# Hybrid SSM and attention layer followed by a routed mixture of experts

A Trainium2 kernel in raw Bass, and a series of changes to it. Each change is traced through the code, then its result is given.

The kernel handles 256 tokens with one instruction program per engine, ordered against one another by semaphore counts. State-space and attention stages use the eight PSUM banks in turn and leave their sum in `acc`; DVE then fixes each token's slot per expert and the number of passes, and adds a shared expert to `acc`. The 64 experts run in eight batches of eight, four pairs to a batch: PE gathers tokens through `Pm`, runs `up`, `turn` and `down` for each pair, and combines the results in `ps[6]` and `ps[7]`, from which DVE adds them into `acc`. SP streams expert weights into four slots of `ring`, pair `p` taking slots `2 * (p % 2)` and the next, and holds each reload on `up_done` and `down_done`. Experts with more than 64 tokens are covered by repeated passes, up to four.

## The inputs

The reference program's inputs, by name, type and shape:

~~~text
x: float32 [1, 256, 1024]
g_mix: float32 [1, 1024]
w_in: float32 [1, 1024, 2048]
lam_re: float32 [1, 32, 64]
lam_im: float32 [1, 32, 64]
b_re: float32 [1, 32, 64, 16]
b_im: float32 [1, 32, 64, 16]
c_re: float32 [1, 32, 16, 64]
c_im: float32 [1, 32, 16, 64]
d_skip: float32 [1, 512]
log_step: float32 [1, 32]
w_glu: float32 [1, 512, 512]
b_glu: float32 [1, 512]
g_q: float32 [1, 64]
g_k: float32 [1, 64]
g_out_ssm: float32 [1, 512]
g_out_att: float32 [1, 512]
w_out: float32 [1, 1024, 1024]
g_ffn: float32 [1, 1024]
w_router: float32 [1, 1024, 64]
router_bias: float32 [1, 64]
e_w1: float32 [1, 64, 1024, 256]
e_w3: float32 [1, 64, 1024, 256]
e_w2: float32 [1, 64, 256, 1024]
s_w1: float32 [1, 1024, 256]
s_w3: float32 [1, 1024, 256]
s_w2: float32 [1, 256, 1024]
~~~

## The kernel

This version passes the check below. Parts that the changes do not touch are left out, as marked.

~~~python
from contextlib import ExitStack
import numpy as np
import concourse.bass as bass
from concourse import mybir
FP32 = mybir.dt.float32
BF16 = mybir.dt.bfloat16
I32 = mybir.dt.int32
ALU = mybir.AluOpType
ACT = mybir.ActivationFunctionType
AX = mybir.AxisListType
D = 1024
T = 256
DS = 512
KT = D // 128
G, P, H = 32, 64, 16
PR = G // 2
L = 8
C = T // L
NH, DH = 8, 64
E, TOPK, NG, GE, TOPG = 64, 8, 8, 8, 4
F = 256
SLOTS = 64
EB = 8
NB = E // EB
NPAIR = EB // 2
EPS = 1e-6
ROUTED_SCALE = 2.5
BIG = 3.0e38
TWO_PI = 2 * np.pi
PI_DOWN = 3.1415925
ROUND_MAGIC = 12582912.0
RSQRT_MAGIC = 1597463007.0
def two_pi_parts():
    parts, rest = [], TWO_PI
    for bits in (10, 10, 24):
        scale = 2.0 ** (bits - 1 - np.floor(np.log2(abs(rest))))
        part = float(np.round(rest * scale) / scale)
        parts.append(float(np.float32(part)))
        rest -= parts[-1]
    return parts
def build(nc, I, out):
    ctx = ExitStack()
    with ctx:
        def sb(name, words, dt=FP32, parts=128):
            return ctx.enter_context(nc.sbuf_tensor(name, [parts, words], dt))
        def sem(name):
            return ctx.enter_context(nc.semaphore(name))
        SLOT_W = 3 * 2048
# ... lines 49 to 57 left out
        ps = [ctx.enter_context(nc.psum_tensor(f"bank{i}", [128, 512], FP32)) for i in range(8)]
        taken = {}
        def piece(region, words, size):
            at = taken.get(words, 0)
            taken[words] = at + size
            assert at + size <= region.shape[1], (words, at + size)
            return region[:, at:at + size]
# ... lines 65 to 72 left out
        U = piece(ring, "s5", G * C)
        UV = U.rearrange("p (g c) -> p g c", g=G)
# ... lines 75 to 78 left out
        PW = [par(9 * PR).rearrange("p (k r) -> p k r", k=9) for _ in range(2)]
# ... lines 80 to 119 left out
        PG = reg_d[:, 512:1536].rearrange("p (a e s) -> p a e s", a=2, e=EB)
# ... lines 121 to 160 left out
        PADE = E + EB
# ... lines 162 to 164 left out
        taken["small"] += 1
        mx = sm(2)
        gsum = sm(2)
        pos_b, gate_b = sm(2 * EB), sm(2 * EB)
        pos_b, gate_b = (w.rearrange("p (a e) -> p a e", a=2) for w in (pos_b, gate_b))
        names = """x_in gm_in params_in gains_in b_in c_in wu_in wq_in wk_in wv_in wo_in glu_in sh_in wr_in bias_in
        ident_ready negtri_ready iota_ready trib_ready onesb_ready lower_ready
        ones_ready ssx_ready xs_ready xT_even xT_odd xt_done spread_ready par_t_done par_evac ct_evac
        step_ready a_ready th_ready exps_ready u_done u_evac U_ready qk_done qk_evac qk_normed
        v_done v_evac gq_ready qkT_done qkT_act qkT_dve
        Et_ready Bbar_ready G_ready E_done E_act E_dve K_done K_evac diag_ready T_zero T_dma V_done S_ready
        z_done zc_ready e_ready ln_ready sp_ready L_ready zi_done w_ready wm_ready pv_done pv_act
        y5_done y5_gelu ytok_ready yT_done yT_act yT_dve zg_done sig_ready sqs_ready ys_ready sso_done sso_evac
        opa_done ops_done h_ready ssh_ready hs_ready hT_done hT_act hT_dve p1_ready rest_ready p2_ready
        parts_ready lg_done scores_ready mask_ready pos_done route_ready pbuilt
        slots_chain pos_moved dve_chain pool_chain sh_up sh_silu sh_act sh_T sh_actT shd_done shared_added
        gath_done xa xd gt_done gm_act gm_dve up_done silu_done act_ready t_done actT_ready down_done ya yd
        comb_mm comb_done out_done""".split()
        S = {n: sem(n) for n in names}
        w13_in = [sem(f"w13_in{s}") for s in range(4)]
        w2_in = [sem(f"w2_in{s}") for s in range(4)]
        def chunked(ap):
            return ap.rearrange("p (c q a) -> p a q c", q=4, a=2)
        block = ctx.enter_context(nc.Block())
        @block.sync
        def _(sp):
# ... lines 191 to 220 left out
            sp.dma_start(w_glu, I["w_glu"].rearrange("o (k p) n -> p (o k) n", k=4)).then_inc(S["glu_in"], 16)
            sp.wait_ge(S["T_zero"], 1)
            sp.wait_ge(S["diag_ready"], 1)
            for j in range(L):
                sp.dma_start(TmV[16 * j:16 * j + 16, :, 16 * j:128], Kv[:, :, 0:128 - 16 * j]).then_inc(S["T_dma"], 16)
            sp.wait_ge(S["v_done"], 2)
            for w, n in enumerate(("s_w1", "s_w3")):
                sp.dma_start(sh13[:, w], I[n].rearrange("o (p k) f -> (o p) k f", k=KT)).then_inc(S["sh_in"], 16)
            sp.dma_start(sh2, I["s_w2"].rearrange("o (p j) n -> (o p) j n", j=2)).then_inc(S["sh_in"], 16)
            w1v = I["e_w1"].rearrange("o e (p k) f -> (o e) p k f", k=KT)
            w3v = I["e_w3"].rearrange("o e (p k) f -> (o e) p k f", k=KT)
            w2v = I["e_w2"].rearrange("o e (p j) n -> (o e) p j n", j=2)
            def load_pair(b, p, n=None):
                if n is not None:
                    sp.wait_ge(S["up_done"], n - 1)
                for i in range(2):
                    s = 2 * (p % 2) + i
                    e = b * EB + (2 * p + i)
                    sp.dma_start(slot13[s][:, 0], w1v[bass.ds(e, 1)].rearrange("o p k f -> (o p) k f")).then_inc(w13_in[s], 16)
                    sp.dma_start(slot13[s][:, 1], w3v[bass.ds(e, 1)].rearrange("o p k f -> (o p) k f")).then_inc(w13_in[s], 16)
                if n is not None:
                    sp.wait_ge(S["down_done"], n - 1)
                for i in range(2):
                    s = 2 * (p % 2) + i
                    e = b * EB + (2 * p + i)
                    sp.dma_start(slot2[s], w2v[bass.ds(e, 1)].rearrange("o p j n -> (o p) j n")).then_inc(w2_in[s], 16)
            sp.wait_ge(S["y5_done"], 2)
            load_pair(0, 0)
            load_pair(0, 1)
            sp.wait_ge(S["zg_done"], 4)
            sp.dma_start(w_rt, I["w_router"].rearrange("o (p k) e -> (o p) k e", k=KT)).then_inc(S["wr_in"], 16)
            sp.dma_start(bias_bc, I["router_bias"].to_broadcast([128, E])).then_inc(S["bias_in"], 16)
            with sp.Fori(0, NB - 1) as b:
                for p, nb in ((2, b), (3, b), (0, b + 1), (1, b + 1)):
                    load_pair(nb, p, nb * NPAIR + p)
            for p in (2, 3):
                load_pair(NB - 1, p, (NB - 1) * NPAIR + p)
            sp.wait_ge(S["route_ready"], 1)
            n_pass = sp.value_load(passes[0:1, :], min_val=1, max_val=4)
            with sp.If(n_pass > 1):
                with sp.Fori(1, n_pass) as r:
                    with sp.Fori(0, NB) as b:
                        for p in range(NPAIR):
                            load_pair(b, p, (r * NB + b) * NPAIR + p)
            sp.wait_ge(S["comb_done"], n_pass * (NB * 4))
            ov = out.rearrange("o (c q a) d -> q c (o a d)", q=4, a=2)
            for q in range(4):
                sp.dma_start(ov[q], acc[32 * q:32 * q + 32, :]).then_inc(S["out_done"], 16)
            sp.wait_ge(S["out_done"], 64)
        @block.gpsimd
        def _(pool):
            n = [0]
            def step(ins):
                n[0] += 1
                ins.then_inc(S["pool_chain"], 1)
                pool.wait_ge(S["pool_chain"], n[0])
            step(nc.gpsimd.memset(ident[:, :], 0.0))
            nc.gpsimd.affine_select(out=ident[:, :], in_=ident[:, :], compare_op=ALU.not_equal, fill=1.0,
# ... lines 279 to 285 left out
            def causal(buf, done):
                d = buf.rearrange("p (b t) -> p b t", b=3)[:, 0::2, :]
                nc.gpsimd.affine_select(out=d, in_=d, compare_op=ALU.is_gt, fill=0.0, base=0,
                                        pattern=[[0, 2], [1, 128]], channel_multiplier=-1).then_inc(S[done], 1)
# ... lines 290 to 308 left out
        def _(pe):
            def mm(out_, lhsT, rhs, start=True, stop=True, **kw):
                return nc.tensor.matmul(out_, lhsT, rhs, start=start, stop=stop, **kw)
# ... lines 312 to 345 left out
            for n in range(8):
                if n >= 2:
                    pe.wait_ge(S["E_act" if n % 2 == 0 else "E_dve"], n // 2)
                for m in range(4):
                    r, i = (4 * n + m) // 2, m % 2
                    last = nc.tensor.transpose(ps[n % 2][:, 128 * m:128 * m + 128],
                                               Et[i][:, 128 * r:128 * r + 128], ident[:, :])
                last.then_inc(S["E_done"], 1)
            pe.wait_ge(S["Bbar_ready"], 1)
            pe.wait_ge(S["G_ready"], 1)
            for n in range(8):
                if n < 2:
                    pe.wait_ge(S["E_act" if n % 2 == 0 else "E_dve"], 4)
                else:
                    pe.wait_ge(S["K_evac"], n - 1)
                for m in range(4):
                    r, rows = 4 * (n // 2) + m, slice(64 * (n % 2), 64 * (n % 2) + 64)
                    for i in range(2):
                        last = mm(ps[n % 2][0:16, 128 * m:128 * m + 128], Bbar[i][rows, r, :],
                                  GmV[i][rows, r, 0:8, :], i == 0, i == 1)
                last.then_inc(S["K_done"], 1)
            pe.wait_ge(S["K_evac"], 8)
            pe.wait_ge(S["U_ready"], 1)
            for i in range(2):
                for g in range(G):
                    r, s0 = g // 2, 64 * (g % 2)
# ... lines 372 to 386 left out
            def scores_of(h):
                m, rows = h // 2, slice(64 * (h % 2), 64 * (h % 2) + 64)
                z = ps[2 + h % 4]
                if h >= 4:
                    pe.wait_ge(S["w_ready"], h - 3)
                mm(z[:, 0:256], kT[rows, m, 0:128], qT[rows, m, :], True, False, skip_group_check=True)
                mm(z[:, 256:384], kT[rows, m, 128:256], qT[rows, m, 128:256], False, False,
                   skip_group_check=True).then_inc(S["z_done"], 1)
            def add_logs(h):
                z, Lm = ps[2 + h % 4], attL[h % 2]
                pe.wait_ge(S["L_ready"], h + 1)
                mm(z[:, 0:256], negtri[:, :], Lm[:, 0:256], False, False, skip_group_check=True)
                mm(z[:, 128:256], negones[:, :], Lm[:, 256:384], False, False, skip_group_check=True)
                mm(z[:, 256:384], negtri[:, :], Lm[:, 256:384], False, True, skip_group_check=True).then_inc(S["zi_done"], 1)
            def values_of(h):
                m, rows = h // 2, slice(64 * (h % 2), 64 * (h % 2) + 64)
                o = ps[6 + m % 2]
                if h % 2 == 0 and h >= 4:
                    pe.wait_ge(S["pv_act"], m - 1)
                pe.wait_ge(S["wm_ready"], h + 1)
                mm(o[rows, 0:256], v[:, 0, DH * h:DH * h + DH], attW[h % 2][:, 0:256], True, False, skip_group_check=True)
                last = mm(o[rows, 128:256], v[:, 1, DH * h:DH * h + DH], attW[h % 2][:, 256:384], False, True, skip_group_check=True)
                last.then_inc(S["pv_done"], 1)
            pe.wait_ge(S["qkT_act"], 2)
# ... lines 411 to 419 left out
                    if h + 2 < NH:
                        scores_of(h + 2)
                if h >= 1:
                    values_of(h - 1)
            pe.wait_ge(S["S_ready"], 1)
            pe.wait_ge(S["T_dma"], L * 16)
            Sr, Si = (scan_t[n].rearrange("p (r c) -> p r c", r=PR) for n in (4, 5))
            for g in range(G):
                r, rows = g // 2, slice(64 * (g % 2), 64 * (g % 2) + 64)
                o = ps[g % 2][:, C * r:C * r + C]
                mm(o, GmV[0][rows, r, 1:9, :], Sr[rows, r, :], True, False)
                mm(o, GmV[1][rows, r, 1:9, :], Si[rows, r, :], False, False)
                last = mm(o, TmV[:, g, :], UV[:, g, :], False, True)
                if g >= G - 2:
                    last.then_inc(S["y5_done"], 1)
            pe.wait_ge(S["pv_act"], 4)
            for a in range(2):
                for m in range(4):
                    last = mm(ps[7][:, 2 + a:3 + a], sqa[:, m, 128 * a:128 * a + 128], ones_col, m == 0, m == 3)
            last.then_inc(S["sso_done"], 1)
            pe.wait_ge(S["wo_in"], 16)
            for a in range(2):
                for hf in range(2):
                    for k in range(4):
                        last = mm(ps[2 + 2 * a + hf][:, :], mixT[:, 4 + k, 128 * a:128 * a + 128],
                                  w_out[:, 4 + k, 512 * hf:512 * hf + 512], k == 0, k == 3)
                    last.then_inc(S["opa_done"], 1)
            pe.wait_ge(S["ytok_ready"], 1)
# ... lines 448 to 491 left out
            for a in range(2):
                for k in range(KT):
                    last = mm(ps[a][:, :], hn2T[:, k, 128 * a:128 * a + 128], sh13[:, :, k, :], k == 0, k == KT - 1)
                last.then_inc(S["sh_up"], 1)
            pe.wait_ge(S["mask_ready"], 1)
            pe.wait_ge(S["trib_ready"], 1)
# ... lines 498 to 503 left out
            for a in range(2):
                pe.wait_ge(S["sh_act"], a + 1)
                av = act_o[a].rearrange("p (m j) -> p j m", j=2)
                for j in range(2):
                    last = nc.tensor.transpose(ps[4 + a][:, 128 * j:128 * j + 128], av[:, j, :], ident[:, :])
                last.then_inc(S["sh_T"], 1)
            for a in range(2):
                pe.wait_ge(S["sh_actT"], a + 1)
                if a:
                    pe.wait_ge(S["shared_added"], 2)
                for hf in range(2):
                    for j in range(2):
                        last = mm(ps[2 + hf][:, :], actT[a][:, j, :], sh2[:, j, 512 * hf:512 * hf + 512], j == 0, j == 1)
                    last.then_inc(S["shd_done"], 1)
            pe.wait_ge(S["shared_added"], 4)
            pe.wait_ge(S["route_ready"], 1)
            def up(it, p):
                for i in range(2):
                    pe.wait_ge(w13_in[2 * (p % 2) + i], (it * 2 + (p // 2 + 1)) * 32)
                for k in range(KT):
                    for i in range(2):
                        e = 2 * p + i
                        last = mm(ps[p % 2][64 * i:64 * i + 64, :], xTg[:, k, SLOTS * e:SLOTS * e + SLOTS],
                                  slot13[2 * (p % 2) + i][:, :, k, :], k == 0, k == KT - 1)
                last.then_inc(S["up_done"], 1)
            def turn(it, p):
                n = it * NPAIR + p
                pe.wait_ge(S["act_ready"], n + 1)
                av = act_o[p % 2].rearrange("p (m j) -> p j m", j=2)
                for j in range(2):
                    last = nc.tensor.transpose(ps[4 + p % 2][:, 128 * j:128 * j + 128], av[:, j, :], ident[:, :])
                last.then_inc(S["t_done"], 1)
            def down(it, p):
                n = it * NPAIR + p
                pe.wait_ge(S["actT_ready"], n + 1)
                for i in range(2):
                    pe.wait_ge(w2_in[2 * (p % 2) + i], (it * 2 + (p // 2 + 1)) * 16)
                pe.wait_ge(S["ya"], n)
                pe.wait_ge(S["yd"], n)
                for hf in range(2):
                    for j in range(2):
                        for i in range(2):
                            last = mm(ps[2 + hf][64 * i:64 * i + 64, :], actT[p % 2][:, j, 64 * i:64 * i + 64],
                                      slot2[2 * (p % 2) + i][:, j, 512 * hf:512 * hf + 512], j == 0, j == 1)
                last.then_inc(S["down_done"], 1)
            def batch(r, b):
                it = r * NB + b
                pe.wait_ge(S["pbuilt"], r * (NB + 1) + b + 1)
                pe.wait_ge(S["comb_done"], it * 4)
                for k in range(KT):
                    if k >= 2:
                        pe.wait_ge(S["xa" if k % 2 == 0 else "xd"], it * 4 + k // 2)
                    for a in range(2):
                        for n in range(3):
                            last = mm(ps[6 + k % 2][:, :], parts[n][:, a, k, :], Pm[:, a], a + n == 0, a + n == 3)
                    last.then_inc(S["gath_done"], 1)
                for a in range(2):
                    pe.wait_ge(S["xa" if a == 0 else "xd"], it * 4 + 4)
                    for n in range(NPAIR):
                        last = nc.tensor.transpose(ps[6 + a][:, 128 * n:128 * n + 128],
                                                   PG[:, a, 2 * n:2 * n + 2, :], ident[:, :])
                    last.then_inc(S["gt_done"], 1)
                up(it, 0)
                up(it, 1)
                turn(it, 0)
                up(it, 2)
                down(it, 0)
                turn(it, 1)
                up(it, 3)
                down(it, 1)
                turn(it, 2)
                turn(it, 3)
                down(it, 2)
                down(it, 3)
                pe.wait_ge(S["gm_act"], it + 1)
                pe.wait_ge(S["gm_dve"], it + 1)
                pe.wait_ge(S["ya"], it * NPAIR + NPAIR)
                pe.wait_ge(S["yd"], it * NPAIR + NPAIR)
                for c in range(4):
                    a, hf = c // 2, c % 2
                    if c >= 2:
                        pe.wait_ge(S["comb_done"], it * 4 + (c - 1))
                    for n in range(NPAIR):
                        last = mm(ps[6 + c % 2][:, :], GmT[:, n, a, :], ysb[:, n, 512 * hf:512 * hf + 512], n == 0, n == NPAIR - 1)
                    last.then_inc(S["comb_mm"], 1)
            with pe.Fori(0, NB) as b:
                batch(0, b)
            n_pass = pe.value_load(passes[0:1, :], min_val=1, max_val=4)
            with pe.If(n_pass > 1):
                with pe.Fori(1, n_pass) as r:
                    with pe.Fori(0, NB) as b:
                        batch(r, b)
        @block.scalar
        def _(act):
            def copy(out_, in_, scale=1.0):
                return nc.scalar.activation(out_, in_, ACT.Copy, scale=scale)
            act.wait_ge(S["x_in"], 64)
# ... lines 601 to 603 left out
            for k in range(1, KT, 2):
                act.wait_ge(S["xt_done"], k + 1)
                copy(hnC[:, k, :], ps[k][:, 0:256], scale=g_mix[:, k:k + 1])
                copy(chunked(hnT[:, k, :]), ps[k][:, 0:256].rearrange("p (a q c) -> p a q c", a=2, q=4),
                     scale=g_mix[:, k:k + 1]).then_inc(S["xT_odd"], 1)
            for i in range(2):
                act.wait_ge(S["par_t_done"], 2 + i)
                for half in range(2):
                    src = ps[5 + i][64 * half:64 * half + 64, :].rearrange("p (r i h) -> p r i h", r=PR, i=2)[:, :, half, :]
                    copy(Ct[i][64 * half:64 * half + 64, :, :], src).then_inc(S["ct_evac"], 1)
            uvv = uev.rearrange("p (g a h) -> p a g h", g=G, a=2)
            for a in range(2):
                act.wait_ge(S["u_done"], a + 1)
                copy(uvv[:, a], ps[a][:, :].rearrange("p (g h) -> p g h", g=G)).then_inc(S["u_evac"], 1)
            act.wait_ge(S["par_evac"], 1)
            nc.scalar.activation(ls, ls, ACT.Exp).then_inc(S["step_ready"], 1)
# ... lines 620 to 625 left out
            for n in (0, 1):
                for a in range(2):
                    bank = ps[2 + n + 2 * a]
                    act.wait_ge(S["qk_done"], 2 * n + a + 1)
                    nc.scalar.activation(sqtmp[:, 1024 * a + 512 * n:1024 * a + 512 * n + 512], bank[:, :], ACT.Square)
                    copy(qk[:, a, 512 * n:512 * n + 512], bank[:, :]).then_inc(S["qk_evac"], 1)
            for n in range(0, 8, 2):
                act.wait_ge(S["E_done"], n + 1)
                copy(Em[:, 512 * n:512 * n + 512], ps[0][:, :]).then_inc(S["E_act"], 1)
            act.wait_ge(S["E_done"], 8)
            for n in range(8):
                act.wait_ge(S["K_done"], n + 1)
                copy(Kv[:, 8 * (n // 2) + n % 2:8 * (n // 2) + 8:2, :],
                     ps[n % 2][0:H, :].rearrange("p (m x) -> p m x", m=4)).then_inc(S["K_evac"], 1)
            for a in range(2):
                act.wait_ge(S["v_done"], a + 1)
                copy(v[:, a, :], ps[6 + a][:, :]).then_inc(S["v_evac"], 1)
            act.wait_ge(S["gq_ready"], 1)
            for n in (0, 1):
                act.wait_ge(S["qkT_done"], n + 1)
                copy(qT[:, 2 * n:2 * n + 2, :], ps[2 + n][:, :].rearrange("p (m t) -> p m t", m=2), scale=gq).then_inc(S["qkT_act"], 1)
            def exp_log(h):
                act.wait_ge(S["zc_ready"], h + 1)
                nc.scalar.activation(attE[h % 2], attE[h % 2], ACT.Exp).then_inc(S["e_ready"], 1)
                act.wait_ge(S["e_ready"], h + 1)
                nc.scalar.activation(attE[h % 2], attE[h % 2], ACT.Ln, bias=ones_col).then_inc(S["ln_ready"], 1)
            def weights(h):
                act.wait_ge(S["zi_done"], h + 1)
                if h >= 2:
                    act.wait_ge(S["pv_done"], h - 1)
                nc.scalar.activation(attW[h % 2], ps[2 + h % 4][:, 0:384], ACT.Exp).then_inc(S["w_ready"], 1)
            def evac_pv(m):
                act.wait_ge(S["pv_done"], 2 * m + 2)
                src = ps[6 + m % 2][:, 0:256].rearrange("p (c q a) -> p a q c", q=4, a=2)
                nc.scalar.activation(sqa[:, m, :].rearrange("p (a q c) -> p a q c", a=2, q=4), src, ACT.Square)
                copy(mixT[:, 4 + m, :].rearrange("p (a q c) -> p a q c", a=2, q=4), src, scale=g_oa[:, m:m + 1]).then_inc(S["pv_act"], 1)
            exp_log(0)
            for h in range(NH):
                if h + 1 < NH:
                    exp_log(h + 1)
                weights(h)
                if h >= 3 and h % 2 == 1:
                    evac_pv((h - 3) // 2)
            evac_pv(3)
            for i in range(2):
                act.wait_ge(S["y5_done"], i + 1)
                nc.scalar.activation(ygel.rearrange("p (r i c) -> p i r c", r=PR, i=2)[:, i], ps[i][:, :].rearrange("p (r c) -> p r c", r=PR), ACT.Gelu_apprx_tanh).then_inc(S["y5_gelu"], 1)
            act.wait_ge(S["yT_done"], 1)
            copy(mixT[:, 0:2, :], ps[0][:, :].rearrange("p (m t) -> p m t", m=2)).then_inc(S["yT_act"], 1)
            for m in range(4):
                act.wait_ge(S["zg_done"], 2 * (m // 2) + 2)
                nc.scalar.activation(sigt[:, m, :], ps[m // 2][:, 256 * (m % 2):256 * (m % 2) + 256], ACT.Sigmoid,
                                     bias=b_glu[:, m:m + 1]).then_inc(S["sig_ready"], 1)
            for a in range(2):
                act.wait_ge(S["h_ready"], 1 + a)
                nc.scalar.activation(sqtmp[:, 1024 * a:1024 * a + 1024], acc[:, D * a:D * a + D], ACT.Square,
                                     accum_out=ssx[:, a:a + 1]).then_inc(S["ssh_ready"], 1)
            for k in range(1, KT, 2):
                act.wait_ge(S["hT_done"], k + 1)
                copy(hn2T[:, k, :], ps[k][:, 0:256], scale=g_ffn[:, k:k + 1]).then_inc(S["hT_act"], 1)
            act.wait_ge(S["lg_done"], 1)
            nc.scalar.activation(scores, ps[7][:, 0:2 * E].rearrange("p (a e) -> p a e", a=2), ACT.Sigmoid).then_inc(S["scores_ready"], 1)
            copy(parts[0], hs).then_inc(S["p1_ready"], 1)
            act.wait_ge(S["rest_ready"], 1)
            copy(parts[1], rest).then_inc(S["p2_ready"], 1)
            for a in range(2):
                act.wait_ge(S["sh_up"], a + 1)
                nc.scalar.activation(silu_o[a], ps[a][:, 0:256], ACT.Silu).then_inc(S["sh_silu"], 1)
            for a in range(2):
                act.wait_ge(S["sh_T"], a + 1)
                copy(actT[a], ps[4 + a][:, 0:256].rearrange("p (j s) -> p j s", j=2)).then_inc(S["sh_actT"], 1)
            def silu(it, p):
                act.wait_ge(S["up_done"], it * NPAIR + (p + 1))
                nc.scalar.activation(silu_o[p % 2], ps[p % 2][:, 0:256], ACT.Silu).then_inc(S["silu_done"], 1)
            def turned(it, p):
                act.wait_ge(S["t_done"], it * NPAIR + (p + 1))
                copy(actT[p % 2], ps[4 + p % 2][:, 0:256].rearrange("p (j s) -> p j s", j=2)).then_inc(S["actT_ready"], 1)
            def y_out(it, p):
                act.wait_ge(S["down_done"], it * NPAIR + (p + 1))
                copy(ysb[:, p, 0:512], ps[2][:, :]).then_inc(S["ya"], 1)
            def batch(r, b):
                it = r * NB + b
                for k in range(0, KT, 2):
                    act.wait_ge(S["gath_done"], it * KT + (k + 1))
                    copy(xTg[:, k, :], ps[6][:, :], scale=g_ffn[:, k:k + 1]).then_inc(S["xa"], 1)
                act.wait_ge(S["gt_done"], it * 2 + 1)
                copy(GmT[:, :, 0, :], ps[6][:, :].rearrange("p (n t) -> p n t", n=NPAIR)).then_inc(S["gm_act"], 1)
                silu(it, 0)
                silu(it, 1)
                turned(it, 0)
                silu(it, 2)
                y_out(it, 0)
                turned(it, 1)
                silu(it, 3)
                y_out(it, 1)
                turned(it, 2)
                turned(it, 3)
                y_out(it, 2)
                y_out(it, 3)
# ... lines 725 to 732 left out
        def _(dve):
            n = [0]
            def step(ins):
                n[0] += 1
                ins.then_inc(S["dve_chain"], 1)
                dve.wait_ge(S["dve_chain"], n[0])
            def tt(out_, a, b, op):
                return nc.vector.tensor_tensor(out_, a, b, op)
            def ts(out_, a, s1, op0, s2=None, op1=ALU.bypass):
                return nc.vector.tensor_scalar(out_, a, s1, s2, op0, op1)
            def stt(out_, a, s1, b, op0, op1):
                return nc.vector.scalar_tensor_tensor(out=out_, in0=a, scalar=s1, in1=b, op0=op0, op1=op1)
            def rsqrt_of_mean(ss, w, count):
                m, y, t = nm[:, 0:w], ny[:, 0:w], nt[:, 0:w]
                step(ts(m, ss, 1.0 / count, ALU.mult, EPS, ALU.add))
                ts(nh[:, 0:w], m, -0.5, ALU.mult)
                step(ts(y.bitcast(I32), m.bitcast(I32), -0.5, ALU.mult, RSQRT_MAGIC, ALU.add))
                for _ in range(3):
                    step(tt(t, y, y, ALU.mult))
                    step(tt(t, t, nh[:, 0:w], ALU.mult))
                    step(stt(y, t, 1.5, y, ALU.add, ALU.mult))
                return y
            def cmul(outs, x, y, tmps, done=step):
                ta, tb, tc, td = tmps
                tt(ta, x[0], y[0], ALU.mult)
                tt(tb, x[1], y[1], ALU.mult)
                tt(tc, x[0], y[1], ALU.mult)
                step(tt(td, x[1], y[0], ALU.mult))
                tt(outs[0], ta, tb, ALU.subtract)
                done(tt(outs[1], tc, td, ALU.add))
# ... lines 763 to 814 left out
            def over_h(w):
                return w.unsqueeze(2).to_broadcast([128, PR, H])
# ... lines 817 to 878 left out
            step(tt(Kdiag, ident[0:H, 0:H].unsqueeze(1).to_broadcast([H, G, H]),
                    dT[0:H, :].unsqueeze(2).to_broadcast([H, G, H]), ALU.mult))
            dve.wait_ge(S["K_evac"], 8)
            tt(Kv[:, :, 0:H], Kv[:, :, 0:H], Kdiag, ALU.add).then_inc(S["diag_ready"], 1)
            dve.wait_ge(S["V_done"], 2)
            s3 = [w.rearrange("p (r c) -> p r c", r=PR) for w in scan_t]
# ... lines 885 to 910 left out
            def clamp(h):
                dve.wait_ge(S["z_done"], h + 1)
                if h >= 2:
                    dve.wait_ge(S["sp_ready"], h - 1)
                ts(attE[h % 2], ps[2 + h % 4][:, 0:384], 80.0, ALU.min).then_inc(S["zc_ready"], 1)
            def softplus(h):
                dve.wait_ge(S["ln_ready"], h + 1)
                if h >= 2:
                    dve.wait_ge(S["zi_done"], h - 1)
                tt(attL[h % 2], attE[h % 2], ps[2 + h % 4][:, 0:384], ALU.max).then_inc(S["sp_ready"], 1)
# ... lines 921 to 928 left out
            step(nc.vector.tensor_copy(rso[:, 2:4], y))
            dve.wait_ge(S["y5_gelu"], 2)
            nc.vector.transpose(ytok.rearrange("p (a g h) -> p g a h", a=2, g=G), ygel.rearrange("p (g a h) -> p g a h", g=G, a=2)).then_inc(S["ytok_ready"], 1)
            def add_projection(a, hf, bank, col):
                part = acc[:, D * a + 512 * hf:D * a + 512 * hf + 512]
                return stt(part, bank[:, :], rso[:, col + a:col + a + 1], part, ALU.mult, ALU.add)
            for a in range(2):
                for hf in range(2):
                    dve.wait_ge(S["opa_done"], 2 * a + hf + 1)
                    last = add_projection(a, hf, ps[2 + 2 * a + hf], 2)
            step(last)
# ... lines 940 to 955 left out
            for a in range(2):
                for hf in range(2):
                    dve.wait_ge(S["ops_done"], 2 * a + hf + 1)
                    last = add_projection(a, hf, ps[(0, 1, 6, 7)[2 * a + hf]], 0)
                last.then_inc(S["h_ready"], 1)
# ... lines 961 to 1003 left out
            step(ts(pos[:, :, 0:E], pos[:, :, 0:E], -1.0, ALU.add))
            step(ts(mx[:, 1:2], mx[:, 0:1], float(SLOTS), ALU.is_gt, 1.0, ALU.add))
            for most in (2 * SLOTS, 3 * SLOTS):
                step(stt(mx[:, 1:2], mx[:, 0:1], float(most), mx[:, 1:2], ALU.is_gt, ALU.add))
            nc.vector.tensor_copy(passes, mx[:, 1:2]).then_inc(S["route_ready"], 1)
            dve.wait_ge(S["p1_ready"], 1)
            tt(rest, hs, parts[0], ALU.subtract).then_inc(S["rest_ready"], 1)
            for a in range(2):
                dve.wait_ge(S["sh_silu"], a + 1)
                tt(act_o[a], silu_o[a], ps[a][:, 256:512], ALU.mult).then_inc(S["sh_act"], 1)
            def build_slots(n_built, b):
                nc.vector.tensor_copy(pos_b, pos[:, :, bass.ds(b * EB, EB)])
                nc.vector.tensor_copy(gate_b, gate[:, :, bass.ds(b * EB, EB)]).then_inc(S["slots_chain"], 1)
                dve.wait_ge(S["slots_chain"], n_built * 2 + 1)
                for a in range(2):
                    last = tt(Pm[:, a], iota.unsqueeze(1).to_broadcast([128, EB, SLOTS]),
                              pos_b[:, a].unsqueeze(2).to_broadcast([128, EB, SLOTS]), ALU.is_equal)
                last.then_inc(S["slots_chain"], 1)
                dve.wait_ge(S["slots_chain"], n_built * 2 + 2)
                for a in range(2):
                    last = tt(PG[:, a], Pm[:, a], gate_b[:, a].unsqueeze(2).to_broadcast([128, EB, SLOTS]), ALU.mult)
                last.then_inc(S["pbuilt"], 1)
            dve.wait_ge(S["parts_ready"], 1)
            dve.wait_ge(S["iota_ready"], 1)
            build_slots(0, 0)
            for a in range(2):
                for hf in range(2):
                    dve.wait_ge(S["shd_done"], 2 * a + hf + 1)
                    part = acc[:, D * a + 512 * hf:D * a + 512 * hf + 512]
                    tt(part, part, ps[2 + hf][:, :], ALU.add).then_inc(S["shared_added"], 1)
            dve.wait_ge(S["shared_added"], 4)
            def activate(it, p):
                dve.wait_ge(S["silu_done"], it * NPAIR + (p + 1))
                tt(act_o[p % 2], silu_o[p % 2], ps[p % 2][:, 256:512], ALU.mult).then_inc(S["act_ready"], 1)
            def y_out(it, p):
                dve.wait_ge(S["down_done"], it * NPAIR + (p + 1))
                nc.vector.tensor_copy(ysb[:, p, 512:1024], ps[3][:, :]).then_inc(S["yd"], 1)
            def batch(r, b):
                it = r * NB + b
                for k in range(1, KT, 2):
                    dve.wait_ge(S["gath_done"], it * KT + (k + 1))
                    ts(xTg[:, k, :], ps[7][:, :], g_ffn[:, k:k + 1], ALU.mult).then_inc(S["xd"], 1)
                dve.wait_ge(S["gt_done"], it * 2 + 2)
                nc.vector.tensor_copy(GmT[:, :, 1, :], ps[7][:, :].rearrange("p (n t) -> p n t", n=NPAIR)).then_inc(S["gm_dve"], 1)
                activate(it, 0)
                activate(it, 1)
                build_slots(r * (NB + 1) + (b + 1), b + 1)
                activate(it, 2)
                y_out(it, 0)
                activate(it, 3)
                y_out(it, 1)
                y_out(it, 2)
                y_out(it, 3)
                dve.wait_ge(S["comb_done"], it * 4)
                for c in range(4):
                    dve.wait_ge(S["comb_mm"], it * 4 + (c + 1))
                    part = acc[:, 512 * c:512 * c + 512]
                    tt(part, part, ps[6 + c % 2][:, :], ALU.add).then_inc(S["comb_done"], 1)
            with dve.Fori(0, NB) as b:
                batch(0, b)
            n_pass = dve.value_load(passes[0:1, :], min_val=1, max_val=4)
            with dve.If(n_pass > 1):
                with dve.Fori(1, n_pass) as r:
                    dve.wait_ge(S["gt_done"], r * (NB * 2))
                    ts(pos[:, :, 0:E], pos[:, :, 0:E], -float(SLOTS), ALU.add).then_inc(S["pos_moved"], 1)
                    dve.wait_ge(S["pos_moved"], r)
                    build_slots(r * (NB + 1), 0)
                    with dve.Fori(0, NB) as b:
                        batch(r, b)
_INS = ["x", "g_mix", "w_in", "lam_re", "lam_im", "b_re", "b_im", "c_re", "c_im", "d_skip", "log_step", "w_glu",
        "b_glu", "g_q", "g_k", "g_out_ssm", "g_out_att", "w_out", "g_ffn", "w_router", "router_bias", "e_w1", "e_w3",
        "e_w2", "s_w1", "s_w3", "s_w2"]
def kernel(**inputs):
    import numpy as _np
# ... lines 1078 to 1082 left out
    for name in _INS:
        a = _np.ascontiguousarray(inputs[name])
        arrays[f"in_{name}"] = a
        args[name] = nc.dram_tensor(f"in_{name}", a.shape, _mybir.dt.from_np(a.dtype), kind="ExternalInput").ap()
    out = nc.dram_tensor("out_h", (1, T, D), FP32, kind="ExternalOutput").ap()
# ... lines 1088 to 1091 left out
~~~

## The check

Each version is built for the chip and then run in the instruction-level simulator with its race detector on. The run must end, and the outputs must be finite and agree with the reference within bounds. A version can fail by a data race (a PSUM bank conflict among them), a semaphore race, a deadlock, NaN or inf, wrong values, a read of memory that it has not written, or a refusal by the build. The simulator fills memory that was never written with NaN and refuses most reads of bytes that still belong to an earlier tile.

## Change 1, to the kernel above

~~~diff
--- before.py
+++ after.py
@@ -230,20 +230,19 @@
             w1v = I["e_w1"].rearrange("o e (p k) f -> (o e) p k f", k=KT)
             w3v = I["e_w3"].rearrange("o e (p k) f -> (o e) p k f", k=KT)
             w2v = I["e_w2"].rearrange("o e (p j) n -> (o e) p j n", j=2)
-            def load_pair(b, p, n=None):
-                if n is not None:
-                    sp.wait_ge(S["up_done"], n - 1)
+            def load_pair(b, p):
                 for i in range(2):
                     s = 2 * (p % 2) + i
                     e = b * EB + (2 * p + i)
                     sp.dma_start(slot13[s][:, 0], w1v[bass.ds(e, 1)].rearrange("o p k f -> (o p) k f")).then_inc(w13_in[s], 16)
                     sp.dma_start(slot13[s][:, 1], w3v[bass.ds(e, 1)].rearrange("o p k f -> (o p) k f")).then_inc(w13_in[s], 16)
-                if n is not None:
-                    sp.wait_ge(S["down_done"], n - 1)
                 for i in range(2):
                     s = 2 * (p % 2) + i
                     e = b * EB + (2 * p + i)
                     sp.dma_start(slot2[s], w2v[bass.ds(e, 1)].rearrange("o p j n -> (o p) j n")).then_inc(w2_in[s], 16)
+            def after_pair(n):
+                sp.wait_ge(S["up_done"], n - 1)
+                sp.wait_ge(S["down_done"], n - 1)
             sp.wait_ge(S["y5_done"], 2)
             load_pair(0, 0)
             load_pair(0, 1)
@@ -252,16 +251,19 @@
             sp.dma_start(bias_bc, I["router_bias"].to_broadcast([128, E])).then_inc(S["bias_in"], 16)
             with sp.Fori(0, NB - 1) as b:
                 for p, nb in ((2, b), (3, b), (0, b + 1), (1, b + 1)):
-                    load_pair(nb, p, nb * NPAIR + p)
+                    after_pair(nb * NPAIR + p)
+                    load_pair(nb, p)
             for p in (2, 3):
-                load_pair(NB - 1, p, (NB - 1) * NPAIR + p)
+                after_pair((NB - 1) * NPAIR + p)
+                load_pair(NB - 1, p)
             sp.wait_ge(S["route_ready"], 1)
             n_pass = sp.value_load(passes[0:1, :], min_val=1, max_val=4)
             with sp.If(n_pass > 1):
                 with sp.Fori(1, n_pass) as r:
                     with sp.Fori(0, NB) as b:
                         for p in range(NPAIR):
-                            load_pair(b, p, (r * NB + b) * NPAIR + p)
+                            after_pair((r * NB + b) * NPAIR + p)
+                            load_pair(b, p)
             sp.wait_ge(S["comb_done"], n_pass * (NB * 4))
             ov = out.rearrange("o (c q a) d -> q c (o a d)", q=4, a=2)
             for q in range(4):
@@ -359,7 +361,8 @@
                 else:
                     pe.wait_ge(S["K_evac"], n - 1)
                 for m in range(4):
-                    r, rows = 4 * (n // 2) + m, slice(64 * (n % 2), 64 * (n % 2) + 64)
+                    g = 4 * n + m
+                    r, rows = g // 2, slice(64 * (g % 2), 64 * (g % 2) + 64)
                     for i in range(2):
                         last = mm(ps[n % 2][0:16, 128 * m:128 * m + 128], Bbar[i][rows, r, :],
                                   GmV[i][rows, r, 0:8, :], i == 0, i == 1)
@@ -426,11 +429,11 @@
             Sr, Si = (scan_t[n].rearrange("p (r c) -> p r c", r=PR) for n in (4, 5))
             for g in range(G):
                 r, rows = g // 2, slice(64 * (g % 2), 64 * (g % 2) + 64)
-                o = ps[g % 2][:, C * r:C * r + C]
+                o = ps[g // 16][:, C * (g % 16):C * (g % 16) + C]
                 mm(o, GmV[0][rows, r, 1:9, :], Sr[rows, r, :], True, False)
                 mm(o, GmV[1][rows, r, 1:9, :], Si[rows, r, :], False, False)
                 last = mm(o, TmV[:, g, :], UV[:, g, :], False, True)
-                if g >= G - 2:
+                if g % 16 == 15:
                     last.then_inc(S["y5_done"], 1)
             pe.wait_ge(S["pv_act"], 4)
             for a in range(2):
@@ -635,8 +638,7 @@
             act.wait_ge(S["E_done"], 8)
             for n in range(8):
                 act.wait_ge(S["K_done"], n + 1)
-                copy(Kv[:, 8 * (n // 2) + n % 2:8 * (n // 2) + 8:2, :],
-                     ps[n % 2][0:H, :].rearrange("p (m x) -> p m x", m=4)).then_inc(S["K_evac"], 1)
+                copy(ring[0:H, 512 * n:512 * n + 512], ps[n % 2][0:H, :]).then_inc(S["K_evac"], 1)
             for a in range(2):
                 act.wait_ge(S["v_done"], a + 1)
                 copy(v[:, a, :], ps[6 + a][:, :]).then_inc(S["v_evac"], 1)
@@ -669,7 +671,7 @@
             evac_pv(3)
             for i in range(2):
                 act.wait_ge(S["y5_done"], i + 1)
-                nc.scalar.activation(ygel.rearrange("p (r i c) -> p i r c", r=PR, i=2)[:, i], ps[i][:, :].rearrange("p (r c) -> p r c", r=PR), ACT.Gelu_apprx_tanh).then_inc(S["y5_gelu"], 1)
+                nc.scalar.activation(ygel[:, 512 * i:512 * i + 512], ps[i][:, :], ACT.Gelu_apprx_tanh).then_inc(S["y5_gelu"], 1)
             act.wait_ge(S["yT_done"], 1)
             copy(mixT[:, 0:2, :], ps[0][:, :].rearrange("p (m t) -> p m t", m=2)).then_inc(S["yT_act"], 1)
             for m in range(4):
~~~

The change moves both slot waits into `after_pair`, called before `load_pair`, and reorders the groups in the K evacuation and in the `ps[0]` and `ps[1]` outputs that feed `ygel`. Two things are to be checked: whether each `down_done` count in `after_pair` is reached without PE needing the loads behind it, and whether `Kv` and `ygel` hold each group where their readers expect it.

The first load behind `after_pair` is pair 2, for which SP waits until `up_done` and `down_done` are both 1. PE issues `up(it, 2)` before `down(it, 0)`. `up(0, 2)` needs `w13_in[0]` at 64; `load_pair(0, 0)` gives 32, and the other 32 lie behind a `down_done` of 1, which `down(0, 0)` is the first to give. That circle would stop the kernel, but it sits in the expert batches.

`ygel` receives group g at column 32g, where DVE's transpose reads it. In the K loop, `g = 4 * n + m` makes `rows` follow m, while the bank stays `ps[n % 2]`. For n = 0, m = 0 multiplies `Bbar[i]` on partitions 0–63 and m = 1 on partitions 64–127. Both write partitions 0–15 of `ps[0]`, with no wait between them.

The Trainium skill's PSUM page says that writes from different row tiles of one tiling mode into one bank and quadrant collide unless software orders them. The K loop precedes the `ps[g // 16]` loop, which alternates rows likewise, and the experts, so the collision at m = 1 is met first.

Verdict: it fails with a data race.

Result: the version failed with a data race.

~~~text
PsumBankConflict: PSUM bank conflict (core 0): PE WRITE(bank0) and the earlier PE WRITE(bank0) both use PSUM bank 0, partitions 0-31, and nothing orders them: the earlier instruction is PE instruction #110 and engine PE is only synchronized with PE instructions through #104. PSUM collision: two Tensor Engine matmuls from different row tiles (stationary operands at SBUF partitions 0 and 64, tiling mode 64x32) write the same PSUM bank quadrant (partitions 0-15 and 0-15) without ordering. The PE array runs different row tiles of one tiling mode concurrently; on trn2 this is NRT error 1004 (PSUM_COLLISION) at 4 or more fp32 columns per matmul and silently wrong sums at 1-2 columns. Order the two with a semaphore wait, or put them on different banks. (neuron-cc's scheduler fences such pairs, in a pass concourse does not run; Tile serializes the accesses to each PSUM bank.)
[cut]
~~~

## Change 2, to the kernel above

~~~diff
--- before.py
+++ after.py
@@ -238,12 +238,13 @@
                     e = b * EB + (2 * p + i)
                     sp.dma_start(slot13[s][:, 0], w1v[bass.ds(e, 1)].rearrange("o p k f -> (o p) k f")).then_inc(w13_in[s], 16)
                     sp.dma_start(slot13[s][:, 1], w3v[bass.ds(e, 1)].rearrange("o p k f -> (o p) k f")).then_inc(w13_in[s], 16)
-                if n is not None:
-                    sp.wait_ge(S["down_done"], n - 1)
                 for i in range(2):
                     s = 2 * (p % 2) + i
                     e = b * EB + (2 * p + i)
                     sp.dma_start(slot2[s], w2v[bass.ds(e, 1)].rearrange("o p j n -> (o p) j n")).then_inc(w2_in[s], 16)
+            def after_pair(n):
+                sp.wait_ge(S["up_done"], n - 1)
+                sp.wait_ge(S["down_done"], n - 1)
             sp.wait_ge(S["y5_done"], 2)
             load_pair(0, 0)
             load_pair(0, 1)
@@ -261,7 +262,8 @@
                 with sp.Fori(1, n_pass) as r:
                     with sp.Fori(0, NB) as b:
                         for p in range(NPAIR):
-                            load_pair(b, p, (r * NB + b) * NPAIR + p)
+                            after_pair((r * NB + b) * NPAIR + p)
+                            load_pair(b, p)
             sp.wait_ge(S["comb_done"], n_pass * (NB * 4))
             ov = out.rearrange("o (c q a) d -> q c (o a d)", q=4, a=2)
             for q in range(4):
~~~

The change drops the `down_done` wait from `load_pair`, adds `after_pair` with both waits, and calls it before the loads of the later passes only. Two things are to be checked: whether each first-pass load into `slot2` starts after the `down` that reads the slot's earlier weights, and whether the `after_pair` waits in later passes can be met before `up` needs the loads behind them.

`load_pair` now issues its `slot2` loads after one wait, `up_done` at `n - 1`. Pairs 0 and 2 share slots 0 and 1. Pair 2 in the first trip has n = 2, so `up_done` at 1, given by `up(0, 0)`, lets SP issue all six of its loads, the last two into `slot2[0]` and `slot2[1]`.

PE's order is `up(it, 0)`, `up(it, 1)`, `turn(it, 0)`, `up(it, 2)`, `down(it, 0)`. `down(0, 0)` reads `slot2[0]` after waiting for `w2_in[0]` at 16, which `load_pair(0, 0)` supplied. Pair 2's load into the same slot raises that semaphore to 32, and nothing holds it until `down(0, 0)` has read. Expert 4's weights can be landing in the bytes that PE reads as expert 0's.

In later passes `after_pair` for p = 2 waits for `down_done` at `it * 4 + 1`, from `down(it, 0)`, which PE issues after `up(it, 2)`, which needs the loads behind that wait. That circle exists only with more than one pass. The unordered read of `slot2[0]` comes in the very first batch.

Verdict: it fails with a data race.

Result: the version failed with a data race.

~~~text
RaceCondition: Single-core race (core 0)
READ(ring) without proper synchronization with prior op WRITE(ring) that updates w2_in0 to 32, but this READ only waited on w2_in0 >= 16. The prior op is SDMA packets on HWDGE queue of SP (qSPDynamicHW) engines 0,1,2,3,4,5,6,7,8,9,10,11,12,13,14,15 (#58 on engine 0).
Prior Instruction I-141 :  SP DMACopy out=[dt.float32@ring_set+4096:[[24576, 128], [1, 2048]], R64[SP_bcreg0_lo:SP_bcreg0_hi]] in=[dt.float32@in_e_w2_set:R[SP_tmp_129][[2048, 128], [1, 2048]], R64[SP_bcreg0_lo:SP_bcreg0_hi]] queue=qSPDynamicHW mode=Copy oob_is_err=True cce_op=AluOpType.bypass single_packet=False ant_dge_precooked=True  update:S[w2_in0]+=16
[cut]
~~~

## Change 3, to the kernel above

~~~diff
--- before.py
+++ after.py
@@ -244,6 +244,9 @@
                     s = 2 * (p % 2) + i
                     e = b * EB + (2 * p + i)
                     sp.dma_start(slot2[s], w2v[bass.ds(e, 1)].rearrange("o p j n -> (o p) j n")).then_inc(w2_in[s], 16)
+            def after_pair(n):
+                sp.wait_ge(S["up_done"], n - 1)
+                sp.wait_ge(S["down_done"], n - 1)
             sp.wait_ge(S["y5_done"], 2)
             load_pair(0, 0)
             load_pair(0, 1)
@@ -252,9 +255,11 @@
             sp.dma_start(bias_bc, I["router_bias"].to_broadcast([128, E])).then_inc(S["bias_in"], 16)
             with sp.Fori(0, NB - 1) as b:
                 for p, nb in ((2, b), (3, b), (0, b + 1), (1, b + 1)):
-                    load_pair(nb, p, nb * NPAIR + p)
+                    after_pair(nb * NPAIR + p)
+                    load_pair(nb, p)
             for p in (2, 3):
-                load_pair(NB - 1, p, (NB - 1) * NPAIR + p)
+                after_pair((NB - 1) * NPAIR + p)
+                load_pair(NB - 1, p)
             sp.wait_ge(S["route_ready"], 1)
             n_pass = sp.value_load(passes[0:1, :], min_val=1, max_val=4)
             with sp.If(n_pass > 1):
@@ -426,11 +431,11 @@
             Sr, Si = (scan_t[n].rearrange("p (r c) -> p r c", r=PR) for n in (4, 5))
             for g in range(G):
                 r, rows = g // 2, slice(64 * (g % 2), 64 * (g % 2) + 64)
-                o = ps[g % 2][:, C * r:C * r + C]
+                o = ps[g // 16][:, C * (g % 16):C * (g % 16) + C]
                 mm(o, GmV[0][rows, r, 1:9, :], Sr[rows, r, :], True, False)
                 mm(o, GmV[1][rows, r, 1:9, :], Si[rows, r, :], False, False)
                 last = mm(o, TmV[:, g, :], UV[:, g, :], False, True)
-                if g >= G - 2:
+                if g % 16 == 15:
                     last.then_inc(S["y5_done"], 1)
             pe.wait_ge(S["pv_act"], 4)
             for a in range(2):
~~~

The change uses `after_pair` before the first-pass loads in place of the waits inside `load_pair`, and has PE put groups 0–15 in `ps[0]` and 16–31 in `ps[1]`. Two things are to be checked: whether the Gelu writes to `ygel` place each group of `ps[i]` at its own columns, and whether `after_pair`'s `down_done` counts are reached without the loads they hold back.

PE now puts group 16i + j at column 32j of `ps[i]`. The Gelu line still uses `"p (r i c) -> p i r c"`, which sends block j of `ps[i]` to block 2j + i of `ygel`, and DVE's transpose takes block g as group g. Group 1 lands in block 2; only groups 0 and 31 are in place, so the values would be wrong.

For pair 2 `after_pair` needs `down_done` at 1. `down(0, 0)` follows `up(0, 2)` on PE, and `up(0, 2)` needs `w13_in[0]` at 64, half of it behind that wait. This circle would stop the expert batches.

Both lie behind the group loop itself. There `rows` is 0–63 for g = 0 and 64–127 for g = 1, and `ps[g // 16]` is `ps[0]` for both. Their `GmV` products write all 128 partitions of that bank, with no wait in the loop. By the Trainium skill's PSUM page, different row tiles of one tiling mode may not write one bank and quadrant unordered. The collision arises at g = 1, before Gelu's `y5_done` at g = 15.

Verdict: it fails with a data race.

Result: the version failed with a data race.

~~~text
PsumBankConflict: PSUM bank conflict (core 0): PE WRITE(bank0) and the earlier PE WRITE(bank0) both use PSUM bank 0, partitions 0-31, and nothing orders them: the earlier instruction is PE instruction #326 and engine PE is only synchronized with PE instructions through #320. PSUM collision: two Tensor Engine matmuls from different row tiles (stationary operands at SBUF partitions 0 and 64, tiling mode 64x128) write the same PSUM bank quadrant (partitions 0-127 and 0-127) without ordering. The PE array runs different row tiles of one tiling mode concurrently; on trn2 this is NRT error 1004 (PSUM_COLLISION) at 4 or more fp32 columns per matmul and silently wrong sums at 1-2 columns. Order the two with a semaphore wait, or put them on different banks. (neuron-cc's scheduler fences such pairs, in a pass concourse does not run; Tile serializes the accesses to each PSUM bank.)
[cut]
~~~

## Change 4, to the kernel above

~~~diff
--- before.py
+++ after.py
@@ -582,7 +582,7 @@
                 for c in range(4):
                     a, hf = c // 2, c % 2
                     if c >= 2:
-                        pe.wait_ge(S["comb_done"], it * 4 + (c - 1))
+                        pe.wait_ge(S["comb_done"], it * 4 + c)
                     for n in range(NPAIR):
                         last = mm(ps[6 + c % 2][:, :], GmT[:, n, a, :], ysb[:, n, 512 * hf:512 * hf + 512], n == 0, n == NPAIR - 1)
                     last.then_inc(S["comb_mm"], 1)
~~~

The change raises the `comb_done` count that PE waits for before combine chunks 2 and 3 from `it * 4 + (c - 1)` to `it * 4 + c`. Two things are to be checked: whether DVE can reach that count from the `comb_mm` increments already issued, and whether `ps[6 + c % 2]` has been added into `acc` before chunk `c` overwrites it.

Before chunk 2 PE has issued chunks 0 and 1, each ending in `last.then_inc(S["comb_mm"], 1)`, so `comb_mm` rises to `it * 4 + 2`. DVE's add of chunk c waits for `it * 4 + (c + 1)` and raises `comb_done` by one, on top of the `it * 4` from earlier batches. Two adds can therefore run, giving `it * 4 + 2`, the count now asked for at c = 2. Before chunk 3 three products are issued and three adds give `it * 4 + 3`. DVE does get to this loop: PE has already seen `yd` at `it * NPAIR + NPAIR`, from DVE's last `y_out`. No wait needs a product that stands behind it.

Chunk 2 overwrites `ps[6]`, read by the add of chunk 0; chunk 3 overwrites `ps[7]`, read by the add of chunk 1. The add of chunk 2 cannot start until `comb_mm` is `it * 4 + 3`, so a count of `it * 4 + 2` consists of adds 0 and 1. A count of `it * 4 + 3` consists of adds 0, 1 and 2. Each bank has been added into `acc` before its next product starts.

Verdict: it passes the check.

Result: the version passed the check.

## Change 5, to the kernel above

~~~diff
--- before.py
+++ after.py
@@ -538,8 +538,9 @@
                 pe.wait_ge(S["actT_ready"], n + 1)
                 for i in range(2):
                     pe.wait_ge(w2_in[2 * (p % 2) + i], (it * 2 + (p // 2 + 1)) * 16)
-                pe.wait_ge(S["ya"], n)
-                pe.wait_ge(S["yd"], n)
+                if p:
+                    pe.wait_ge(S["ya"], n)
+                    pe.wait_ge(S["yd"], n)
                 for hf in range(2):
                     for j in range(2):
                         for i in range(2):
~~~

The change makes `down` wait on `ya` and `yd` only when `p` is nonzero, so the first pair of each batch skips both waits. Two things are to be checked: whether the previous batch's waits order all reads of `ps[2]` and `ps[3]` before `down(it, 0)`, and whether in the first batch the `shared_added` wait orders the shared-expert reads of those banks before it.

`ps[2]` is read by ACT's `y_out`, which raises `ya`, and `ps[3]` by DVE's `y_out`, which raises `yd`, four times each per batch. Before its combine chunks PE waits for both at `it * NPAIR + NPAIR`. The next batch's `down(it, 0)` has n equal to that same number, `(it + 1) * 4` counted from the earlier `it`. PE executes its waits in program order, so the skipped pair would ask for a count already seen. A later pass starts after batch 7 of the pass before it, where the same line stands. For p = 1, 2 and 3 the waits remain.

In the first batch n is 0, and a wait for 0 holds nothing back in any case. The last earlier readers of these banks are DVE's four adds, `tt(part, part, ps[2 + hf][:, :], ALU.add)`, each raising `shared_added` by one. PE waits for `shared_added` at 4 ahead of `route_ready` and of every batch. Four increments are all four adds, so both banks have been read when `down(0, 0)` writes them.

Verdict: it passes the check.

Result: the version passed the check.
